# Reordering the gate and output-projection groups that run beside the GLA steps, with a retuned work split

A Trainium2 kernel in raw Bass, reviewed for correctness before it was run.

## The reference

~~~python
import math
import jax, jax.numpy as jnp
from jax import lax
import numpy as np
D_MODEL = 1024
BATCH = 1
SEQ = 512
DEPTH = 1
HEAD_DIM = 64
RMS_EPS = 1e-6
DSWA_PATTERNS = ((128, 1), (512, 4), (2048, 16))
DSWA_HEADS_PER_GROUP = 4
DSWA_HEADS = len(DSWA_PATTERNS) * DSWA_HEADS_PER_GROUP
DSWA_BLOCK = 128
A_WIDTH = DSWA_HEADS * HEAD_DIM
GLA_HEADS = 4
GLA_DK = D_MODEL // 2 // GLA_HEADS
GLA_DV = D_MODEL // GLA_HEADS
GLA_GATE_RANK = 16
GLA_TAU = 16.0
GLA_CHUNK = 64
DSA_HEADS = 12
IDX_HEADS = 8
IDX_DIM = 64
IDX_TOPK = 256
DSA_QBLOCK = 128
REL_BUCKETS = 32
REL_MAX_DIST = 2048
N_BIAS_HEADS = DSWA_HEADS + DSA_HEADS
D_FF = -(-8 * D_MODEL // (3 * 256)) * 256
PLE_DIM = 256
_IN_WIDTHS = (
    A_WIDTH, A_WIDTH, A_WIDTH,
    GLA_HEADS * GLA_DK, GLA_HEADS * GLA_DK,
    GLA_HEADS * GLA_DV, GLA_HEADS * GLA_DV, GLA_GATE_RANK,
    DSA_HEADS * HEAD_DIM, HEAD_DIM, HEAD_DIM,
    IDX_HEADS * IDX_DIM, IDX_DIM, IDX_HEADS,
)
N_IN = sum(_IN_WIDTHS)
_IN_OFFSETS = tuple(sum(_IN_WIDTHS[:i + 1]) for i in range(len(_IN_WIDTHS) - 1))
kernel_name = "hybrid_dswa_gla_dsa_gated_block"
def rms_norm(x, g):
    xf = x.astype(jnp.float32)
    y = xf * lax.rsqrt(jnp.mean(xf * xf, axis=-1, keepdims=True) + RMS_EPS)
    return (y * g.astype(jnp.float32)).astype(x.dtype)
def rel_bucket(dist):
    max_exact = REL_BUCKETS // 2
    d = jnp.maximum(dist, 0)
    df = jnp.maximum(d, 1).astype(jnp.float32)
    large = max_exact + (jnp.log(df / max_exact) / math.log(REL_MAX_DIST / max_exact)
                         * (REL_BUCKETS - max_exact)).astype(jnp.int32)
    large = jnp.minimum(large, REL_BUCKETS - 1)
    return jnp.where(d < max_exact, d, large)
def dilated_window_group(q, k, v, bias_tab, window, dilation):
    B_, S_, H, Dh = q.shape
    r = dilation
    n = window // dilation
    blk = DSWA_BLOCK
    L = S_ // r
    nblk = -(-L // blk)
    Lp = nblk * blk
    def to_res(t):
        return t.reshape(B_, L, r, H, Dh).transpose(0, 2, 1, 3, 4)
    qr = jnp.pad(to_res(q), ((0, 0), (0, 0), (0, Lp - L), (0, 0), (0, 0)))
    kv_pad = ((0, 0), (0, 0), (blk, Lp - L), (0, 0), (0, 0))
    kr = jnp.pad(to_res(k), kv_pad)
    vr = jnp.pad(to_res(v), kv_pad)
    qb = qr.reshape(B_, r, nblk, blk, H, Dh)
    def band(t):
        tb = t.reshape(B_, r, nblk + 1, blk, H, Dh)
        return jnp.concatenate([tb[:, :, :-1], tb[:, :, 1:]], axis=3)
    kb, vb = band(kr), band(vr)
    iq = jnp.arange(blk)[:, None]
    jk = jnp.arange(2 * blk)[None, :]
    delta = iq - jk + blk
    key_idx = jnp.arange(nblk)[:, None, None] * blk + jk[None] - blk
    valid = (delta >= 0) & (delta <= n) & (key_idx >= 0)
    bias = bias_tab[rel_bucket(delta * r)].transpose(2, 0, 1)
    s = jnp.einsum('brnqhd,brnkhd->brnhqk', qb, kb).astype(jnp.float32) + bias.astype(jnp.float32)
    s = jnp.where(valid[:, None], s, -jnp.inf)
    m = jnp.max(s, axis=-1)
    pexp = jnp.exp(s - m[..., None])
    l = jnp.sum(pexp, axis=-1)
    m = m.transpose(0, 1, 2, 4, 3)
    l = l.transpose(0, 1, 2, 4, 3)
    o = jnp.einsum('brnhqk,brnkhd->brnqhd', pexp, vb.astype(jnp.float32)) / l[..., None]
    def from_res(t):
        rest = t.shape[4:]
        t = t.reshape((B_, r, Lp) + rest)[:, :, :L]
        return jnp.swapaxes(t, 1, 2).reshape((B_, S_) + rest)
    return from_res(o), from_res(m), from_res(l)
def mixer_dilated(q, k, v, bias_tab):
    outs, ms, ls = [], [], []
    for g, (window, dilation) in enumerate(DSWA_PATTERNS):
        sl = slice(g * DSWA_HEADS_PER_GROUP, (g + 1) * DSWA_HEADS_PER_GROUP)
        o, m, l = dilated_window_group(q[:, :, sl], k[:, :, sl], v[:, :, sl], bias_tab[:, sl], window, dilation)
        outs.append(o)
        ms.append(m)
        ls.append(l)
    o = jnp.stack(outs)
    m = jnp.stack(ms)
    l = jnp.stack(ls)
    wts = l * jnp.exp(m - jnp.max(m, axis=0, keepdims=True))
    wts = wts / jnp.sum(wts, axis=0, keepdims=True)
    return jnp.sum(wts[..., None] * o, axis=0)
def mixer_gla(q, k, v, a_low, w_a2, b_a):
    B_, S_, H, dk = q.shape
    dv = v.shape[-1]
    C = GLA_CHUNK
    N = S_ // C
    log_a = jax.nn.log_sigmoid((a_low @ w_a2 + b_a).astype(jnp.float32)) / GLA_TAU
    bcum = jnp.cumsum(log_a.reshape(B_, N, C, H, dk), axis=2)
    qf = q.astype(jnp.float32).reshape(B_, N, C, H, dk) * dk ** -0.5
    kf = k.astype(jnp.float32).reshape(B_, N, C, H, dk)
    vf = v.astype(jnp.float32).reshape(B_, N, C, H, dv)
    b_last = bcum[:, :, -1:]
    q_in = qf * jnp.exp(bcum)
    k_in = kf * jnp.exp(-bcum)
    k_end = kf * jnp.exp(b_last - bcum)
    causal = jnp.tril(jnp.ones((C, C), dtype=bool))
    att = jnp.einsum('bnqhd,bnkhd->bnhqk', q_in, k_in)
    att = jnp.where(causal, att, 0.0)
    o_intra = jnp.einsum('bnhqk,bnkhe->bnqhe', att, vf)
    def step(state, xs):
        qc, kc, vc, dec = xs
        o = jnp.einsum('bqhd,bhde->bqhe', qc, state)
        state = state * dec[..., None] + jnp.einsum('bkhd,bkhe->bhde', kc, vc)
        return state, o
    xs = (jnp.moveaxis(q_in, 1, 0), jnp.moveaxis(k_end, 1, 0), jnp.moveaxis(vf, 1, 0),
          jnp.moveaxis(jnp.exp(b_last[:, :, 0]), 1, 0))
    state0 = jnp.zeros((B_, H, dk, dv), jnp.float32)
    _, o_inter = lax.scan(step, state0, xs)
    o = o_intra + jnp.moveaxis(o_inter, 0, 1)
    return o.reshape(B_, S_, H, dv)
def mixer_dsa(q, k, v, iq, ik, iw, bias_tab):
    B_, S_, H, Dh = q.shape
    topk = min(IDX_TOPK, S_ // 4)
    nb = S_ // DSA_QBLOCK
    pos = jnp.arange(S_)
    ikf = ik.astype(jnp.float32)
    idx_scale = (IDX_HEADS ** -0.5) * (IDX_DIM ** -0.5)
    def blocks(t):
        return jnp.swapaxes(t.reshape((B_, nb, DSA_QBLOCK) + t.shape[2:]), 0, 1)
    def one_block(args):
        qb, iqb, iwb, tq = args
        sc = jax.nn.relu(jnp.einsum('bqhd,bsd->bqhs', iqb.astype(jnp.float32), ikf))
        score = jnp.einsum('bqh,bqhs->bqs', iwb.astype(jnp.float32) * idx_scale, sc)
        visible = pos[None, :] <= tq[:, None]
        score = jnp.where(visible[None], score, -jnp.inf)
        top_s, idx = lax.top_k(score, topk)
        sel_ok = top_s > -jnp.inf
        kg = jax.vmap(lambda kk, ii: kk[ii])(k, idx)
        vg = jax.vmap(lambda vv, ii: vv[ii])(v, idx)
        logits = jnp.einsum('bqhd,bqkd->bhqk', qb, kg).astype(jnp.float32)
        bias = bias_tab[rel_bucket(tq[None, :, None] - idx)].astype(jnp.float32)
        logits = logits + bias.transpose(0, 3, 1, 2)
        logits = jnp.where(sel_ok[:, None], logits, -jnp.inf)
        prob = jax.nn.softmax(logits, axis=-1)
        return jnp.einsum('bhqk,bqkd->bqhd', prob, vg.astype(jnp.float32))
    out = lax.map(one_block, (blocks(q), blocks(iq), blocks(iw), pos.reshape(nb, DSA_QBLOCK)))
    return jnp.swapaxes(out, 0, 1).reshape(B_, S_, H, Dh)
def hybrid_layer(h, p_i, rel_bias, norm_mix, w_in, qn_a, kn_a, qn_c, kn_c, w_alpha2, b_alpha,
                 gla_norm, w_out_a, w_out_b, w_out_c, w_gate, b_gate, w_o, norm_ffn,
                 w_ffn_gate, w_ffn_up, w_ffn_down, norm_ple, w_ple_gate, w_ple_proj):
    B_, S_, _ = h.shape
    dt = h.dtype
    u = rms_norm(h, norm_mix)
    parts = jnp.split(u @ w_in, _IN_OFFSETS, axis=-1)
    a_q, a_k, a_v, b_q, b_k, b_v, b_r, b_al, c_q, c_k, c_v, i_q, i_k, i_w = parts
    def heads(t, nh):
        return t.reshape(B_, S_, nh, -1)
    qa = rms_norm(heads(a_q, DSWA_HEADS), qn_a) * HEAD_DIM ** -0.5
    ka = rms_norm(heads(a_k, DSWA_HEADS), kn_a)
    o_a = mixer_dilated(qa, ka, heads(a_v, DSWA_HEADS), rel_bias[:, :DSWA_HEADS])
    y_a = o_a.reshape(B_, S_, -1).astype(dt) @ w_out_a
    o_b = mixer_gla(heads(b_q, GLA_HEADS), heads(b_k, GLA_HEADS), heads(b_v, GLA_HEADS), b_al, w_alpha2, b_alpha)
    o_b = rms_norm(o_b, gla_norm) * jax.nn.silu(heads(b_r, GLA_HEADS).astype(jnp.float32))
    y_b = o_b.reshape(B_, S_, -1).astype(dt) @ w_out_b
    qc = rms_norm(heads(c_q, DSA_HEADS), qn_c) * HEAD_DIM ** -0.5
    kc = rms_norm(c_k, kn_c)
    o_c = mixer_dsa(qc, kc, c_v, heads(i_q, IDX_HEADS), i_k, i_w, rel_bias[:, DSWA_HEADS:])
    y_c = o_c.reshape(B_, S_, -1).astype(dt) @ w_out_c
    g_a, g_b, g_c = jnp.split(jax.nn.sigmoid(u @ w_gate + b_gate), 3, axis=-1)
    h = h + (g_a * y_a + g_b * y_b + g_c * y_c) @ w_o
    f = rms_norm(h, norm_ffn)
    h = h + (jax.nn.silu(f @ w_ffn_gate) * (f @ w_ffn_up)) @ w_ffn_down
    e = rms_norm(h, norm_ple)
    h = h + jax.nn.sigmoid(e @ w_ple_gate) * (p_i @ w_ple_proj)
    return h
def setup_inputs(seed: int = 0) -> dict:
    key = jax.random.key(seed)
    ks = iter(jax.random.split(key, 32))
    def nrm(shape, scale):
        return jax.random.normal(next(ks), shape, jnp.float32) * scale
    def gain(shape):
        return 1.0 + nrm(shape, 0.05)
    D = D_MODEL
    return {
        "x": nrm((BATCH, SEQ, D), 1.0),
        "p": nrm((DEPTH, BATCH, SEQ, PLE_DIM), 1.0),
        "rel_bias": nrm((REL_BUCKETS, N_BIAS_HEADS), 0.2),
        "norm_mix": gain((DEPTH, D)),
        "w_in": nrm((DEPTH, D, N_IN), D ** -0.5),
        "qn_a": gain((DEPTH, HEAD_DIM)),
        "kn_a": gain((DEPTH, HEAD_DIM)),
        "qn_c": gain((DEPTH, HEAD_DIM)),
        "kn_c": gain((DEPTH, HEAD_DIM)),
        "w_alpha2": nrm((DEPTH, GLA_GATE_RANK, GLA_HEADS * GLA_DK), GLA_GATE_RANK ** -0.5),
        "b_alpha": nrm((DEPTH, GLA_HEADS * GLA_DK), 0.1),
        "gla_norm": gain((DEPTH, GLA_DV)),
        "w_out_a": nrm((DEPTH, DSWA_HEADS_PER_GROUP * HEAD_DIM, D), (DSWA_HEADS_PER_GROUP * HEAD_DIM) ** -0.5),
        "w_out_b": nrm((DEPTH, GLA_HEADS * GLA_DV, D), (GLA_HEADS * GLA_DV) ** -0.5),
        "w_out_c": nrm((DEPTH, DSA_HEADS * HEAD_DIM, D), (DSA_HEADS * HEAD_DIM) ** -0.5),
        "w_gate": nrm((DEPTH, D, 3 * D), D ** -0.5),
        "b_gate": nrm((DEPTH, 3 * D), 0.1),
        "w_o": nrm((DEPTH, D, D), D ** -0.5),
        "norm_ffn": gain((DEPTH, D)),
        "w_ffn_gate": nrm((DEPTH, D, D_FF), D ** -0.5),
        "w_ffn_up": nrm((DEPTH, D, D_FF), D ** -0.5),
        "w_ffn_down": nrm((DEPTH, D_FF, D), D_FF ** -0.5),
        "norm_ple": gain((DEPTH, D)),
        "w_ple_gate": nrm((DEPTH, D, D), D ** -0.5),
        "w_ple_proj": nrm((DEPTH, PLE_DIM, D), PLE_DIM ** -0.5),
    }
def reference(x, p, rel_bias, norm_mix, w_in, qn_a, kn_a, qn_c, kn_c, w_alpha2, b_alpha, gla_norm,
              w_out_a, w_out_b, w_out_c, w_gate, b_gate, w_o, norm_ffn, w_ffn_gate, w_ffn_up,
              w_ffn_down, norm_ple, w_ple_gate, w_ple_proj):
    h = x
    for i in range(DEPTH):
        h = hybrid_layer(h, p[i], rel_bias, norm_mix[i], w_in[i], qn_a[i], kn_a[i], qn_c[i], kn_c[i],
                         w_alpha2[i], b_alpha[i], gla_norm[i], w_out_a[i], w_out_b[i], w_out_c[i],
                         w_gate[i], b_gate[i], w_o[i], norm_ffn[i], w_ffn_gate[i], w_ffn_up[i],
                         w_ffn_down[i], norm_ple[i], w_ple_gate[i], w_ple_proj[i])
    return h
_drawn_inputs = setup_inputs
def setup_inputs(seed=0):
    import zlib
    import numpy as np
    out = dict(_drawn_inputs(seed))
    spreads = {}
    factors = {'qn_a': 8.0,
     'kn_a': 8.0,
     'qn_c': 8.0,
     'kn_c': 8.0,
     'b_alpha': 3.862,
     'gla_norm': 3.583,
     'b_gate': 4.271,
     'norm_ple': 22.812,
     'rel_bias': 4.822}
    for name, (base, spread) in spreads.items():
        noise = np.random.default_rng([zlib.crc32(name.encode()), seed]).standard_normal(out[name].shape)
        drawn = base * np.exp(spread * noise) if base else spread * noise
        out[name] = __import__('jax').numpy.asarray(drawn.astype(out[name].dtype))
    for name, factor in factors.items():
        out[name] = (out[name] * factor).astype(out[name].dtype)
    return out
~~~

## The kernel before

This version passed the check below.

Parts that the change does not touch are left out, as marked.

~~~python
from contextlib import ExitStack
import numpy as np
import concourse.bass as bass
from concourse import mybir
F32 = mybir.dt.float32
F32R = mybir.dt.float32r
ALU = mybir.AluOpType
ACT = mybir.ActivationFunctionType
P = 128
S = 512
D = 1024
KD = D // P
NT = S // P
HD = 64
EPS = 1e-6
A_SLOTS, A_GROUPS = 4, 3
C_HEADS = 12
IDX_HEADS = 8
TOPK = 128
GH, GV, CH = 4, 256, 64
NCH = S // CH
TAU = 16.0
FF = 2816
KF = FF // P
PLE = 256
AVI = 16 + HD + 8
CW = 256
BUCKETS, MAX_DIST = 32, 2048
RV = S + P
DILATIONS = ((128, 1), (512, 4), (2048, 16))
NEG = -1.0e30
HIDDEN = -3.0e38
TAKEN = -3.4e38
T4_SHARE = [3, 1, 1, 2, 1]
LN_EXP = "natural_log_exp_and_others"
_W = (768, 768, 768, 512, 512, 1024, 1024, 16, 768, 64, 64, 512, 64, 8)
(O_AQ, O_AK, O_AV, O_BQ, O_BK, O_BV, O_BR, O_AL, O_CQ, O_CK, O_CV, O_IQ, O_IK, O_IW) = (
    sum(_W[:i]) for i in range(len(_W)))
def shape_tables():
    dist = np.arange(RV) - (P - 1)
    d = np.maximum(dist, 0)
    exact = BUCKETS // 2
    large = exact + (np.log(np.maximum(d, 1).astype(np.float32) / np.float32(exact))
                     / np.float32(np.log(MAX_DIST / exact)) * np.float32(BUCKETS - exact)).astype(np.int32)
    bucket = np.where(d < exact, d, np.minimum(large, BUCKETS - 1))
    onehot = np.zeros((BUCKETS, RV), np.float32)
    onehot[bucket, np.arange(RV)] = 1.0
    mask = np.zeros((24, RV), np.float32)
    mask[:, dist < 0] = NEG
    for g, (window, dilation) in enumerate(DILATIONS):
        mask[4 * g:4 * g + 4, (dist % dilation != 0) | (dist > window)] = NEG
    p, f = np.arange(P)[:, None], np.arange(P)[None, :]
    ident = (p == f).astype(np.float32)
    head_ones = (p // HD == f // HD).astype(np.float32)
    hidden = np.where(f > p, np.float32(HIDDEN), np.float32(0))
    chunk_causal = ((f >= p) & (p // CH == f // CH)).astype(np.float32)
    return onehot, mask, np.concatenate([ident, head_ones, hidden, chunk_causal, np.ones((P, P), np.float32)], 1)
def build(nc, t, out):
    ctx = ExitStack()
    with ctx:
        base = (nc.sbuf_base + 63) // 64 * 64
        place = [base]
        def sb(name, shape, dt, at=None):
            size = int(np.prod(shape[1:])) * 4
            if at is None:
                at = place[0]
                place[0] += (size + 31) // 32 * 32
            return nc.alloc_sbuf_tensor_at(name, shape, dt, offset=at)
        TB = 4 * S
        w_raw = [sb(f"w_raw{i}", [P, KD * CW], F32) for i in range(2)]
        w_hi = [sb(f"w_hi{i}", [P, KD * CW], F32R) for i in range(2)]
        w_lo = [sb(f"w_lo{i}", [P, KD * CW], F32R) for i in range(2)]
        hT = sb("hT", [P, KD, S], F32)
        u_hi = sb("u_hi", [P, KD, S], F32R)
        u_lo = sb("u_lo", [P, KD, S], F32R)
        region = place[0]
        s_hi = sb("s_hi", [P, KF, S], F32R)
        s_lo = sb("s_lo", [P, KF, S], F32R)
        place[0] += 10 * TB
        tables_at = place[0]
        tables = sb("tables", [P, 5 * P], F32)
        ident, head_ones, hidden = (tables[:, i * P:(i + 1) * P] for i in range(3))
        chunk_causal, ones = tables[:, 3 * P:4 * P], tables[:, 4 * P:5 * P]
        vec = sb("vec", [P, 58], F32)
        gains, bg = vec[:, 0:24].rearrange("p (n k) -> p n k", n=3), vec[:, 24:48]
        ba, gg, head_gains = vec[:, 48:52], vec[:, 52:54], vec[:, 54:58]
        iw = sb("iw", [P, NT, 8], F32)
        st = sb("st", [P, 64], F32)
        token_root = st[:, 44:48]
        top8 = sb("top8", [P, 3, 8], F32)
        wa2_sb = sb("wa2_sb", [P, P], F32)
        decay = sb("decay", [P, NCH], F32)
        assert place[0] <= nc.sbuf_usable_end, (place[0], nc.sbuf_usable_end)
        def tile(name, i, n=1, shape=None):
            return nc.alloc_sbuf_tensor_at(name, shape or [P, int(n * S)], F32, offset=region + i * TB)
        x_in_sb = [tile(f"x_in_sb{t_}", 24 + 2 * t_, 2) for t_ in range(NT)]
        onehot_sb, mask_sb, rv_sb = tile("onehot_sb", 8, 2), tile("mask_sb", 10, 2), tile("rv_sb", 50, 2)
        relb_sb, vec_rows = tile("relb_sb", 12), tile("vec_rows", 13)
        xn = [tile(f"xn{t_}", 32 + 2 * t_, 2) for t_ in range(NT)]
        xg = [tile(f"xg{i}", 40 + i, 1, [P, KD // 2, P]) for i in range(4)]
        sq = [tile("sq0", 44), tile("sq1", 45)]
        sq_sum, rstd = tile("sq_sum", 46), tile("rstd", 47)
        normed = [tile("normed0", 48), tile("normed1", 49)]
        qa = [tile(f"qa{i}", 2 + i) for i in range(6)]
        ka = [tile(f"ka{i}", 24 + i) for i in range(6)]
        va = tile("va", 44, 6, [P, NT, 768])
        cq = [tile(f"cq{i}", 16 + i) for i in range(6)]
        iq = [tile(f"iq{i}", 38 + i) for i in range(4)]
        ck, ik = tile("ck", 42), tile("ik", 43)
        cv = nc.alloc_sbuf_tensor_at("cv", [P, NT, HD], F32, offset=region + 37 * TB + TB // 2)
        al = tile("al", 31)
        head_tmp = tile("head_tmp", 53)
        bqk = [tile(f"bqk{i}", 44 + i) for i in range(8)]
        bv = [tile(f"bv{i}", (24, 26, 28, 6)[i], 2) for i in range(NT)]
        sa = [tile("sa0", 50, 3), tile("sa1", 8, 3)]
        pta = [tile("pta0", 32, 3), tile("pta1", 35, 2.5)]
        bias_a = [[tile(f"bias_a{r}{g}", (11, 12, 13, 14, 15, 30)[3 * r + g]) for g in range(3)] for r in range(2)]
        sc = [tile(f"sc{i}", (52, 53, 8, 41)[i]) for i in range(4)]
        ptc = [tile(f"ptc{i}", 38 + i) for i in range(3)]
        bias_c = [tile(f"bias_c{i}", (5, 9, 30, 43)[i]) for i in range(4)]
        score = [None, tile("score1", 2), tile("score2", 3), tile("score3", 4)]
        chosen = [None] + [nc.alloc_sbuf_tensor_at(f"chosen{i - 1}", [P, S], F32R, offset=region + i * TB)
                           for i in (2, 3, 4)]
        ident_r = nc.alloc_sbuf_tensor_at("ident_r", [P, P], F32R, offset=tables_at + 4 * 2 * P)
        relu = [tile("relu0", 52), tile("relu1", 53)]
        g_t = [tile(f"g_t{i}", (2, 3, 4, 5, 20, 21)[i]) for i in range(6)]
        g_state = [tile(f"g_state{i}", 16 + i, 1, [P, 2, GV]) for i in range(4)]
        g_reset = tile("g_reset", 9)
        part = [tile(f"part{d}", 38 + d if d < 6 else 46 + d) for d in range(KD)]
        gate_t = [tile("gate_t0", 8), tile("gate_t1", 30)]
        silu_r = [tile(f"silu_r{i}", 16 + i) for i in range(4)]
        gate_b_t = [tile(f"gate_b_t{i}", 44 + i) for i in range(4)]
        silu_g = [tile("silu_g0", 44), tile("silu_g1", 45)]
        prod = [tile("prod0", 46, 1, [P, 1, S]), tile("prod1", 48, 1, [P, 1, S])]
        sq_row = [tile(f"sq_row{c}", 44 + c, 1, [P, 1, S]) for c in range(2)]
        normed_row = [tile(f"normed_row{c}", 48 + c, 1, [P, 1, S]) for c in range(2)]
        p_sb = tile("p_sb", 50, 2, [P, NT, PLE])
        p_hi, p_lo = (nc.alloc_sbuf_tensor_at(n_, [P, 2, S], F32R, offset=region + i * TB)
                      for n_, i in (("p_hi_sb", 50), ("p_lo_sb", 52)))
        pp = [tile(f"pp{t_}", 2 + 2 * t_, 2) for t_ in range(NT)]
        sig = [tile("sig0", 12, 1, [P, 2, CW]), tile("sig1", 13, 1, [P, 2, CW])]
        out_sb = [tile(f"out_sb{i}", 14 + i, 1, [P, 2, CW]) for i in range(8)]
        merged = [(s_hi[:, i, :], s_lo[:, i, :]) for i in (10, 11, 12, 13, 14, 15, 0, 1)]
        bank = [ctx.enter_context(nc.psum_tensor(f"bank{i}", [P, S], F32)) for i in range(8)]
        QK, TR, OUT, MISC = (2, 3), (4, 5), 6, 7
        def out_bank(u):
            return bank[MISC if u >= 16 and u // 8 % 2 else OUT]
        names = """const_in mix_in vec_in token_ss xn_done xt_done xt_free sq_done sum_done ss_done rstd_done normed_done
            u_hi_done u_lo_done hi_ready lo_ready w_used proj_done head_raw head_sq head_ss head_rstd head_normed
            rv_mm rv_done qk_done s_ready exp_done p_ready t_done t_free pv_done o_hi_done o_lo_done relu_done
            relu_used sel_done v_done b_done gl_L gl_abs gl_min gl_ln gl_scan gl_e gl_qk gl_tk gl_kend gl_att
            gl_attT gl_u gl_state gl_o gl_osq gl_ss gl_r gl_out e_done sig_ready part_done r_done r_prod r_hi r_lo
            m_sum m_hi m_lo h2_done ff_silu ff_scaled ff_hi ff_lo h3_done p_in pt_done p_hi p_lo pp_done
            ple_sig ple_mul ht_done out_ready out_done dve_step act_step hg_in hg_done small_done index_in
            reset_done scratch_done wa2_in vec_turned""".split()
        sem = {n: ctx.enter_context(nc.semaphore(n)) for n in names}
        raw_in = [ctx.enter_context(nc.semaphore(f"raw_in{i}")) for i in range(2)]
        proj_free = [ctx.enter_context(nc.semaphore(f"proj_free{i}")) for i in range(4)]
        qk_free = [ctx.enter_context(nc.semaphore(f"qk_free{i}")) for i in range(2)]
        x_in = [ctx.enter_context(nc.semaphore(f"x_in{i}")) for i in range(NT)]
        bias_a_in = [ctx.enter_context(nc.semaphore(f"bias_a_in{i}")) for i in range(2)]
        bias_c_in = [ctx.enter_context(nc.semaphore(f"bias_c_in{i}")) for i in range(4)]
        def rows(name):
            return t[name][0].rearrange("(k p) n -> p k n", p=P)
        w_in = rows("w_in")
        def cols(w, c0, n=CW):
            return w[:, :, c0:c0 + n]
        slots, groups, g_of = [], [], {}
        def slot(kc, width, loads):
            slots.append((kc, width, loads))
            return len(slots) - 1
        def group(key, n, kind, x=None, c0=0, m=P, kc=KD, toks=None, nc_=None):
            g_of[key] = len(groups)
            groups.append(dict(slot=n, kind=kind, x=x, c0=c0, m=m, kc=kc, toks=toks, n=nc_))
        def u_tile(k):
            return u_hi[:, k, :], u_lo[:, k, :]
        def o_tile(i):
            return s_hi[:, i, :], s_lo[:, i, :]
        def feature_slots(key, w, c0, count, kc=KD, x=u_tile, first=0):
            for i in range(first, count):
                n = slot(kc, CW, [(0, cols(w, c0 + CW * i))])
                for c in range(2):
                    group((key, 2 * i + c), n, "feat", x, P * c, P, kc)
        def token_slots(key, w, c0, count, first=0):
            for i in range(first, count):
                n = slot(KD, CW, [(0, cols(w, c0 + CW * i))])
                for c in range(2):
                    group((key, 2 * i + c), n, "tok", u_tile, 0, toks=(2 * c, 2 * c + 1), nc_=CW)
        token_slots("av", w_in, O_AV, 1)
        feature_slots("aq", w_in, O_AQ, 3)
        feature_slots("ak", w_in, O_AK, 3)
        token_slots("av", w_in, O_AV, 3, first=1)
        T1_GROUPS = len(groups)
        n_ = slot(KD, AVI, [(0, cols(w_in, O_AL, 16)), (16, cols(w_in, O_CV, HD)), (16 + HD, cols(w_in, O_IW, 8))])
        group(("al", 0), n_, "feat", u_tile, 0, AVI)
        feature_slots("iq", w_in, O_IQ, 1)
        group(("cviw", 0), len(slots) - 1, "turn")
        feature_slots("iq", w_in, O_IQ, 2, first=1)
        n_ = slot(KD, CW, [(HD * i, cols(w_in, (O_CK, O_CK, O_IK, O_IK)[i], HD)) for i in range(4)])
        group(("ck", 0), n_, "feat", u_tile, 0)
        group(("ik", 0), n_, "feat", u_tile, P)
        feature_slots("cq", w_in, O_CQ, 3)
        T2_GROUPS = len(groups)
        feature_slots("bq", w_in, O_BQ, 2)
        feature_slots("bk", w_in, O_BK, 2)
        token_slots("bv", w_in, O_BV, 4)
        T3_GROUPS = len(groups)
        B_IN_C = T3_GROUPS - 2
        w_gate = rows("w_gate")
        feature_slots("ga", w_gate, 0, 4)
        n_ = slot(2, D, [(0, rows("w_out_a"))])
        for d_ in range(KD):
            group(("ya", d_), n_, "feat", lambda k: o_tile(k), P * d_, P, 2)
        w_oc, w_ob, w_oo = rows("w_out_c"), rows("w_out_b"), rows("w_o")
        for j_ in range(4):
            for key, w, kc, x in (("gc", w_gate, KD, u_tile), ("yc", w_oc, 6, lambda k: o_tile(10 + k))):
                n_ = slot(kc, CW, [(0, cols(w, (2 * D if key == "gc" else 0) + CW * j_))])
                for c in range(2):
                    group((key, 2 * j_ + c), n_, "feat", x, P * c, P, kc)
        T4_GROUPS = len(groups)
        feature_slots("br", w_in, O_BR, 4)
        for j_ in range(4):
            for key, w, x in (("gb", w_gate, u_tile), ("yb", w_ob, lambda k: o_tile(2 + k))):
                n_ = slot(KD, CW, [(0, cols(w, (D if key == "gb" else 0) + CW * j_))])
                for c in range(2):
                    group((key, 2 * j_ + c), n_, "feat", x, P * c, P, KD)
        feature_slots("wo", w_oo, 0, 4, x=lambda k: merged[k])
        PRE_SLOTS, PRE_GROUPS = len(slots), len(groups)
        assert PRE_SLOTS % 2 == 1
        kind_of = {g: key for key, g in g_of.items()}
        last_group = {}
        uses, bank_of, use_of = [0] * 4, [], []
        for g, gr in enumerate(groups):
            b_ = g % 2 if g < T4_GROUPS else g % 4
            bank_of.append(b_)
            use_of.append(uses[b_])
            if kind_of[g][0] != "wo":
                uses[b_] += 1
            last_group[gr["slot"]] = g
        first_group = {}
        for g, gr in enumerate(groups):
            first_group.setdefault(gr["slot"], g)
        landed, total_ = [], [0, 0]
        for n, (_, _, loads) in enumerate(slots):
            total_[n % 2] += len(loads)
            landed.append(total_[n % 2])
        FFN_N, DOWN_N = PRE_SLOTS, PRE_SLOTS + 2 * (FF // CW)
        DOWN_ROWS = ((0, 6), (6, 6), (12, 5), (17, 5))
        PLE_N = DOWN_N + 4 * (D // CW)
        FFN_G, DOWN_G = PRE_GROUPS, PRE_GROUPS + 4 * (FF // CW)
        PLE_G = DOWN_G + 2 * (D // CW)
        FI, DI = FF // CW, D // CW
        def landed_value(n, i=0):
            if n < PRE_SLOTS:
                return 16 * landed[n]
            return 16 * (total_[n % 2] + (n - PRE_SLOTS) // 2 + 1) + 16 * i
        def raw_view(n, kc, width):
            return w_raw[n % 2][:, 0:kc * width].rearrange("p (k c) -> p k c", k=kc)
        def part_views(n, kc, width):
            return (w_hi[n % 2][:, 0:kc * width].rearrange("p (k c) -> p k c", k=kc),
                    w_lo[n % 2][:, 0:kc * width].rearrange("p (k c) -> p k c", k=kc))
        def wait_slot_used(eng, n):
            if n >= 0:
                eng.wait_ge(sem["proj_done"], last_group[n] + 1)
        units, n_qk, n_tr, n_ready = [], 0, 0, 0
        for u in range(64):
            if u < 16:
                s_, b = u // 4, u % 4
                half = s_ % 2
                kb0 = [max(b - 1, 0), 0, 0]
                subs, blocks, at = [], [], 0
                for g in range(A_GROUPS):
                    hd_ = 4 * g + s_
                    k0, k1 = kb0[g], b + 1
                    subs.append(dict(q=qa[hd_ // 2], k=ka[hd_ // 2], k0=k0 * P, k1=k1 * P, at=at,
                                     bias=bias_a[s_ % 2][g]))
                    for kb in range(k0, k1):
                        blocks.append((at + (kb - k0) * P, va[:, kb, HD * hd_:HD * hd_ + HD]))
                    at += (k1 - k0) * P
                S_, PT_ = sa[u % 2], pta[u % 2]
            else:
                h, b = (u - 16) // 4, (u - 16) % 4
                half = h % 2
                subs = [dict(q=cq[h // 2], k=ck, k0=0, k1=(b + 1) * P, at=0, bias=bias_c[h % 4])]
                blocks = [(kb * P, cv[:, kb, :]) for kb in range(b + 1)]
                at = (b + 1) * P
                S_, PT_ = sc[u % 4], ptc[u % 3]
            if u == 16:
                n_qk += 3 * IDX_HEADS
            chunks = [blocks[i:i + 4] for i in range(0, len(blocks), 4)]
            units.append(dict(b=b, half=half, subs=subs, chunks=chunks, width=at, S=S_, PT=PT_, qk0=n_qk,
                              tr0=n_tr))
            if u >= 16:
                units[-1]["ready"] = (qk_free[n_qk % 2], n_qk // 2 + 1)
            else:
                n_ready += 1
                units[-1]["ready"] = (sem["s_ready"], n_ready)
            n_qk += len(subs)
            n_tr += len(chunks)
        IDX_QK0 = 48
        idx = [(b, h) for b in (1, 2, 3) for h in range(IDX_HEADS)]
        pair_tile = [0, 1, 10, 11, 12, 13, 14, 15]
        def ple_free(g):
            return uses[g % 4] + FI + g // 4
        chains = ([(g_of["aq", i], qa[i], 0) for i in range(6)] + [(g_of["ak", i], ka[i], 1) for i in range(6)]
                  + [(g_of["ck", 0], ck, 3)] + [(g_of["cq", i], cq[i], 2) for i in range(6)])
        chain_at = {c[0]: i for i, c in enumerate(chains)}
        STEPS = 5 * GH
        t4 = list(range(T3_GROUPS + 2, T4_GROUPS))
        work = [groups[g]["kc"] for g in t4]
        share = np.cumsum(T4_SHARE * GH) / (GH * sum(T4_SHARE)) * sum(work)
        t4_step, at, done_ = [], 0, 0
        for j in range(STEPS):
            t4_step.append([])
            while at < len(t4) and done_ + work[at] / 2 <= share[j]:
                t4_step[j].append(t4[at])
                done_ += work[at]
                at += 1
        assert at == len(t4)
        VECS = 16 * 9
        MIX = 16 * 2
        st_ = lambda u, i: st[:, (u % 4) * 8 + i:(u % 4) * 8 + i + 1]
        block = ctx.enter_context(nc.Block())
        @block.sync
        def _(sp):
            def load(n):
                kc, width, loads = slots[n]
                if n >= 2:
                    sp.wait_ge(sem["hi_ready"], n - 1)
                    sp.wait_ge(sem["lo_ready"], n - 1)
                for c0, src in loads:
                    sp.dma_start(raw_view(n, kc, width)[:, :, c0:c0 + src.shape[2]], src).then_inc(raw_in[n % 2], 16)
            x_v = t["x"][0].rearrange("(t p) d -> t p d", p=P)
            for tb in range(NT):
                sp.dma_start(x_in_sb[tb][:, :], x_v[tb]).then_inc(x_in[tb], 16)
                if tb == 1:
                    load(0)
            def by_row(r, name):
                src = t[name][0].rearrange("(k p) -> k p", p=P)
                sp.dma_start(vec_rows[r:r + src.shape[0], 0:P], src).then_inc(sem["vec_in"], 16)
            by_row(8, "norm_ffn")
            by_row(16, "norm_ple")
            by_row(24, "b_gate")
            by_row(48, "b_alpha")
            by_row(52, "gla_norm")
            for i, name in enumerate(("qn_a", "kn_a", "qn_c", "kn_c")):
                src = t[name]
                sp.dma_start(vec_rows[54 + i:55 + i, 0:P].rearrange("r (h c) -> r h c", h=2),
                             bass.AP(tensor=src.tensor, offset=src.offset, ap=[[HD, 1], [0, 2], [1, HD]])).then_inc(
                                 sem["vec_in"], 16)
            for dst, src in ((relb_sb[0:BUCKETS, 0:24], "rel_bias"), (onehot_sb[0:BUCKETS, 0:RV], "c_onehot"),
                             (mask_sb[0:24, 0:RV], "c_mask")):
                sp.dma_start(dst, t[src]).then_inc(sem["const_in"], 16)
            for n in range(1, PRE_SLOTS):
                load(n)
            w_fg, w_fu, w_fd = rows("w_ffn_gate"), rows("w_ffn_up"), rows("w_ffn_down")
            with sp.Fori(0, FI) as i:
                for c, w in enumerate((w_fg, w_fu)):
                    sp.wait_ge(sem["hi_ready"], i * 2 + (FFN_N + c - 1))
                    sp.wait_ge(sem["lo_ready"], i * 2 + (FFN_N + c - 1))
                    sp.dma_start(raw_view(FFN_N + c, KD, CW), w[:, :, bass.ds(i * CW, CW)]).then_inc(
                        raw_in[(FFN_N + c) % 2], 16)
            with sp.Fori(0, DI) as i:
                for c, (k0, kc) in enumerate(DOWN_ROWS):
                    sp.wait_ge(sem["hi_ready"], i * 4 + (DOWN_N + c - 1))
                    sp.wait_ge(sem["lo_ready"], i * 4 + (DOWN_N + c - 1))
                    sp.dma_start(raw_view(DOWN_N + c, kc, CW), w_fd[:, k0:k0 + kc, bass.ds(i * CW, CW)]).then_inc(
                        raw_in[(DOWN_N + c) % 2], 16)
            w_pp, w_pg = rows("w_ple_proj"), rows("w_ple_gate")
            for j in range(5):
                n = PLE_N + j
                sp.wait_ge(sem["hi_ready"], n - 1)
                sp.wait_ge(sem["lo_ready"], n - 1)
                if j == 0:
                    sp.dma_start(raw_view(n, 2, D), w_pp).then_inc(raw_in[n % 2], 16)
                else:
                    sp.dma_start(raw_view(n, KD, CW), cols(w_pg, CW * (j - 1))).then_inc(raw_in[n % 2], 16)
            out_v = out[0].rearrange("(t p) d -> p t d", p=P)
            for i in range(8):
                j, tp = i // 2, i % 2
                sp.wait_ge(sem["out_ready"], i + 1)
                sp.dma_start(out_v[:, 2 * tp:2 * tp + 2, CW * j:CW * j + CW], out_sb[i][:, :, :]).then_inc(
                    sem["out_done"], 16)
            sp.wait_ge(sem["out_done"], 8 * 16)
        @block.gpsimd
        def _(pool):
            def lo(n, kc, width, i2=0):
                pool.wait_ge(sem["hi_ready"], i2 + (n + 1))
                r = slice(0, kc * width)
                pool.tensor_tensor(w_lo[n % 2][:, r], w_raw[n % 2][:, r], w_hi[n % 2][:, r].bitcast(F32),
                                   ALU.subtract).then_inc(sem["lo_ready"], 1)
            for n in range(PRE_SLOTS):
                wait_slot_used(pool, n - 2)
                lo(n, slots[n][0], slots[n][1])
            with pool.Fori(0, FI) as i:
                for c in range(2):
                    lo(FFN_N + c, KD, CW, i * 2)
            with pool.Fori(0, DI) as i:
                for c, (_, kc) in enumerate(DOWN_ROWS):
                    lo(DOWN_N + c, kc, CW, i * 4)
            for j in range(5):
                lo(PLE_N + j, *((2, D) if j == 0 else (KD, CW)))
        @block.scalar
        def _(act):
            own = [0]
            def link(ins):
                own[0] += 1
                ins.then_inc(sem["act_step"], 1)
                act.wait_ge(sem["act_step"], own[0])
            def hi(n, kc=None, width=None, i_landed=0):
                if kc is None:
                    kc, width = slots[n][:2]
                act.wait_ge(raw_in[n % 2], landed_value(n) + i_landed)
                r = slice(0, kc * width)
                act.copy(w_hi[n % 2][:, r], w_raw[n % 2][:, r]).then_inc(sem["hi_ready"], 1)
            begun = set()
            def next_hi(g):
                n = groups[g]["slot"]
                if first_group[n] == g and g not in begun:
                    begun.add(g)
# ... lines 421 to 494 left out
            def exp(u):
                U = units[u]
# ... lines 497 to 499 left out
            def take_probs(u):
                U = units[u]
# ... lines 502 to 603 left out
            def gate_exp(g):
                key, d = kind_of[g]
                if key not in ("ga", "gc", "br", "gb"):
                    return
                dst, bias = {"ga": lambda: (part[d], bg[:, d:d + 1]),
                             "gc": lambda: (gate_t[d % 2], bg[:, 16 + d:17 + d]),
                             "br": lambda: (silu_r[d % 4], 0.0),
                             "gb": lambda: (gate_b_t[d % 4], bg[:, 8 + d:9 + d])}[key]()
                if key == "gc" and d >= 2:
                    act.wait_ge(sem["part_done"], d - 1)
# ... lines 614 to 730 left out
        def _(dve):
# ... lines 732 to 806 left out
            def scores(u):
                U = units[u]
                n = len(U["subs"])
                before = u - 2 if u < 16 else u - 4
                if before >= 0 and (u < 16 or before >= 16):
                    V = units[before]
# ... lines 813 to 838 left out
            def normalise(u):
                U = units[u]
# ... lines 841 to 970 left out
            def gate(g):
                key, d = kind_of[g]
                b_ = bank_of[g]
                if key == "ya":
                    dve.wait_ge(proj_free[bank_of[g_of["ga", d]]], use_of[g_of["ga", d]] + 1)
                    dve.wait_ge(sem["proj_done"], g + 1)
# ... lines 977 to 1102 left out
        def _(pe):
# ... lines 1104 to 1108 left out
            def project(g):
                G = groups[g]
                n, b_ = G["slot"], bank_of[g]
                kc, width, _ = slots[n]
                wh, wl = part_views(n, kc, width)
# ... lines 1114 to 1119 left out
                if G["kind"] == "turn":
                    a = g_of["al", 0]
                    pe.wait_ge(proj_free[bank_of[a]], use_of[a] + 1)
                    for tb in range(NT):
                        last = pe.transpose(bank[b_][:, AVI * tb:AVI * tb + AVI], al[0:AVI, P * tb:P * tb + P],
                                            ident[0:AVI, 0:AVI])
                elif G["kind"] == "feat":
                    c = slice(G["c0"], G["c0"] + G["m"])
                    for k in range(kc):
# ... lines 1129 to 1175 left out
            def qk(u):
                U = units[u]
# ... lines 1178 to 1188 left out
            def turn(u):
                U = units[u]
# ... lines 1191 to 1198 left out
            def values(u):
                U = units[u]
# ... lines 1201 to 1335 left out
            def down(i, first=False):
                for j, (k0, kc) in enumerate(DOWN_ROWS):
# ... lines 1338 to 1340 left out
                    for c in range(2):
                        if j == 0:
                            pe.wait_ge(sem["h2_done"], i * 2 + (2 * KD - 1 + c))
                        for k in range(kc):
                            if first and c == 0:
                                pe.wait_ge(sem["ff_lo"], k0 + k + 1)
                            last = mm3(bank[c][:, :], (wh[:, k, P * c:P * c + P], wl[:, k, P * c:P * c + P]),
                                       o_tile(k0 + k), j == 0 and k == 0, j == 3 and k == kc - 1)
                        if j == 3:
                            last.then_inc(sem["proj_done"], 1)
# ... lines 1351 to 1394 left out
_INS = ["x", "p", "rel_bias", "norm_mix", "w_in", "qn_a", "kn_a", "qn_c", "kn_c", "w_alpha2", "b_alpha", "gla_norm",
        "w_out_a", "w_out_b", "w_out_c", "w_gate", "b_gate", "w_o", "norm_ffn", "w_ffn_gate", "w_ffn_up",
        "w_ffn_down", "norm_ple", "w_ple_gate", "w_ple_proj"]
def kernel(**inputs):
# ... lines 1399 to 1403 left out
    aps = {name: nc.dram_tensor(name, a.shape, mybir.dt.from_np(a.dtype), kind="ExternalInput").ap()
           for name, a in arrays.items()}
    aps["c_scratch"] = nc.dram_tensor("c_scratch", (24, RV), F32, kind="Internal").ap()
    out = nc.dram_tensor("out", (1, S, D), F32, kind="ExternalOutput").ap()
# ... lines 1408 to 1411 left out
~~~

## The change

The change spreads the projection groups that fill TensorE during the GLA mixer more evenly over its twenty steps. The `w_out_a` slot, with its eight short two-tile groups, moves from directly after the `ga` gates to after the first pair of `gc`/`yc` slots. `T4_SHARE` is retuned to match, so that the GLA steps carry a better balance of long and short groups. Slot, bank and semaphore tables are rebuilt from the new order by the same code.

~~~diff
--- before.py
+++ after.py
@@ -30,9 +30,9 @@
 DILATIONS = ((128, 1), (512, 4), (2048, 16))
 NEG = -1.0e30
 HIDDEN = -3.0e38
 TAKEN = -3.4e38
-T4_SHARE = [3, 1, 1, 2, 1]
+T4_SHARE = [6, 2, 3, 3, 2]
 LN_EXP = "natural_log_exp_and_others"
 _W = (768, 768, 768, 512, 512, 1024, 1024, 16, 768, 64, 64, 512, 64, 8)
 (O_AQ, O_AK, O_AV, O_BQ, O_BK, O_BV, O_BR, O_AL, O_CQ, O_CK, O_CV, O_IQ, O_IK, O_IW) = (
     sum(_W[:i]) for i in range(len(_W)))
@@ -207,13 +207,14 @@
         T3_GROUPS = len(groups)
         B_IN_C = T3_GROUPS - 2
         w_gate = rows("w_gate")
         feature_slots("ga", w_gate, 0, 4)
-        n_ = slot(2, D, [(0, rows("w_out_a"))])
-        for d_ in range(KD):
-            group(("ya", d_), n_, "feat", lambda k: o_tile(k), P * d_, P, 2)
         w_oc, w_ob, w_oo = rows("w_out_c"), rows("w_out_b"), rows("w_o")
         for j_ in range(4):
+            if j_ == 1:
+                n_ = slot(2, D, [(0, rows("w_out_a"))])
+                for d_ in range(KD):
+                    group(("ya", d_), n_, "feat", lambda k: o_tile(k), P * d_, P, 2)
             for key, w, kc, x in (("gc", w_gate, KD, u_tile), ("yc", w_oc, 6, lambda k: o_tile(10 + k))):
                 n_ = slot(kc, CW, [(0, cols(w, (2 * D if key == "gc" else 0) + CW * j_))])
                 for c in range(2):
                     group((key, 2 * j_ + c), n_, "feat", x, P * c, P, kc)
~~~

## The check

The check is the build for the chip, then a run in the instruction-level simulator with its race detector on. The run must end, and the outputs must be finite and agree with the reference within bounds. The ways it can end:

A. it passes
B. a data race: two accesses to the same memory (SBUF, PSUM or DRAM) that nothing orders, a PSUM bank conflict among them
C. a semaphore race: a wait that different increments can meet, or an increment or clear that is not ordered with a wait and can change what the wait sees
D. deadlock or hang: instructions wait on each other for ever, whether the build finds the cycle, the simulator stops, or the run times out
E. NaN or inf turns up in an output or on the way
F. wrong values: finite, but they differ from the reference by more than the check allows
G. a read of memory that was never written or still holds another tile's data, or an access out of bounds
H. the build refuses the kernel: no space, an operand or instruction that the hardware rules do not allow, or a check of the builder such as low-precision accumulation
I. the chip stops the program with an error

## The review, before the run

**Order of the groups.** T1, T2 and T3 hold 18, 14 and 16 groups, so `T3_GROUPS` is 48. Before the change the order was ga 48–55, ya 56–63, then gc/yc pairs from 64 to 79. After it, ga is 48–55, gc0 and gc1 are 56–57, yc0 and yc1 are 58–59, ya0–ya7 are 60–67, and gc2 is 68. `T4_GROUPS` stays 80, and `PRE_SLOTS` is unchanged and still odd.

**Slots and weights.** The `w_out_a` slot moves from 28 to 30. `slot(2, D, ...)` fills 2·1024 = 2048 columns, which is `KD * CW`, so it fits either buffer. `landed`, `first_group` and `last_group` are recomputed from the lists, so load and reuse waits follow the new order.

**Banks.** `bank_of` and `use_of` are rebuilt. gc0 and yc0 are on bank 0; gc1 and yc1 are on bank 1. The wait `dve.wait_ge(proj_free[bank_of[g_of["ga", d]]], ...)` is still met by an earlier group. Counting per bank remains valid.

**Share.** The sum is 16 per head and 64 over four heads. The work in `t4` is 6·8 + 8·2 + 8·8 + 8·6 = 176. The final share is exactly 176, so `assert at == len(t4)` holds. Steps 0–4 take the six remaining ga groups, step 5 takes gc0 and gc1, step 7 takes yc0 and yc1, and ya runs through steps 8, 9 and 10. yc7 remains in step 19 as before, so the last use of `gate_t` against GLA's tiles 8 and 30 does not move.

**gate_t.** It has two buffers. gc d waits `act.wait_ge(sem["part_done"], d - 1)`, so gc2 needs one count. That fits one increment per yc, and yc0 still precedes gc2. There is no cycle here.

**Older users of tiles 8 and 30.** gc0 now writes `gate_t[0]`, which is `sc[2]`'s tile, eight groups sooner. It still runs in step 5, after the C units. ScalarE's wait for the projection follows the earlier PE transposes. This looks safe.

**C outputs.** yc0 reads `o_tile(10 + k)` in step 7 instead of step 9. If the PE's only wait for those tiles sat on the first ya group, yc0 would now run ahead of it. The hidden lines decide this. It is a secondary risk of a race.

**part, the place that deserves least trust.** `gate_exp` maps ga to `part[d]`, so ScalarE leaves the gate value there. The ya branch of `gate` waits for ga's release and for its own projection. It must then multiply by the ya bank, making `part[d]` = g_a·y_a.

The yc branch has to add g_c·y_c somewhere that lasts until the merge with yb. `gate_t` holds only two tiles and is reused every second d, so the accumulator is `part[d]`. The `part_done` wait on gc reuse fits that reading.

These two steps do not commute, and `gate` is not in the diff. For d = 0 and 1, yc now runs before ya. The old result was g_a·y_a + g_c·y_c. The new order gives (g_a + g_c·y_c)·y_a. If yc adds as described, the C term is multiplied by y_a as well.

DVE cannot postpone these yc groups, because two projection banks are recycled in group order and PE would stall. For d ≥ 2, ya still precedes yc.

The accesses themselves look ordered. yc0 waits for a later release on ga0's own bank, so ScalarE's write of `part[0]` has finished. The detector would therefore have nothing to report.

Two of the eight feature tiles, 256 of 1024 features on every token, would be wrong before `w_o` spreads them over every output feature. These steps multiply and add, so the values should be finite.

The only escape is a hidden yc branch that handles arriving first. The old order never needed one.

Chances: A 0.11, B 0.11, C 0.02, D 0.04, E 0.03, F 0.66, G 0.01, H 0.01, I 0.01.

Forecast: F

## The result

The version gave wrong values.

~~~text
output 0 (1, 512, 1024): relative error 2.419e-01 (under 2e-2 is asked for); farthest at (0, 398, 345): -3.700047492980957 for -7.8478827476501465
~~~

## The repair

A later version passed the same check. Against the failing version:

~~~diff
--- before.py
+++ after.py
@@ -25,19 +25,19 @@
 PLE = 256
 AVI = 16 + HD + 8
 CW = 256
 BUCKETS, MAX_DIST = 32, 2048
 RV = S + P
 DILATIONS = ((128, 1), (512, 4), (2048, 16))
 NEG = -1.0e30
 HIDDEN = -3.0e38
 TAKEN = -3.4e38
-T4_SHARE = [6, 2, 3, 3, 2]
+T4_SHARE = [5, 2, 3, 3, 2]
 LN_EXP = "natural_log_exp_and_others"
 _W = (768, 768, 768, 512, 512, 1024, 1024, 16, 768, 64, 64, 512, 64, 8)
 (O_AQ, O_AK, O_AV, O_BQ, O_BK, O_BV, O_BR, O_AL, O_CQ, O_CK, O_CV, O_IQ, O_IK, O_IW) = (
     sum(_W[:i]) for i in range(len(_W)))
 def shape_tables():
     dist = np.arange(RV) - (P - 1)
     d = np.maximum(dist, 0)
     exact = BUCKETS // 2
     large = exact + (np.log(np.maximum(d, 1).astype(np.float32) / np.float32(exact))
@@ -204,26 +204,26 @@
         feature_slots("bq", w_in, O_BQ, 2)
         feature_slots("bk", w_in, O_BK, 2)
         token_slots("bv", w_in, O_BV, 4)
         T3_GROUPS = len(groups)
         B_IN_C = T3_GROUPS - 2
         w_gate = rows("w_gate")
         feature_slots("ga", w_gate, 0, 4)
         w_oc, w_ob, w_oo = rows("w_out_c"), rows("w_out_b"), rows("w_o")
         for j_ in range(4):
-            if j_ == 1:
-                n_ = slot(2, D, [(0, rows("w_out_a"))])
-                for d_ in range(KD):
-                    group(("ya", d_), n_, "feat", lambda k: o_tile(k), P * d_, P, 2)
             for key, w, kc, x in (("gc", w_gate, KD, u_tile), ("yc", w_oc, 6, lambda k: o_tile(10 + k))):
                 n_ = slot(kc, CW, [(0, cols(w, (2 * D if key == "gc" else 0) + CW * j_))])
                 for c in range(2):
                     group((key, 2 * j_ + c), n_, "feat", x, P * c, P, kc)
+                if j_ == 0 and key == "gc":
+                    n_ = slot(2, D, [(0, rows("w_out_a"))])
+                    for d_ in range(KD):
+                        group(("ya", d_), n_, "feat", lambda k: o_tile(k), P * d_, P, 2)
         T4_GROUPS = len(groups)
         feature_slots("br", w_in, O_BR, 4)
         for j_ in range(4):
             for key, w, x in (("gb", w_gate, u_tile), ("yb", w_ob, lambda k: o_tile(2 + k))):
                 n_ = slot(KD, CW, [(0, cols(w, (D if key == "gb" else 0) + CW * j_))])
                 for c in range(2):
                     group((key, 2 * j_ + c), n_, "feat", x, P * c, P, KD)
         feature_slots("wo", w_oo, 0, 4, x=lambda k: merged[k])
         PRE_SLOTS, PRE_GROUPS = len(slots), len(groups)
~~~

## Which parts matter

Each of these was run through the same check:

- only the part of the repair at lines 34 to 34 (from `T4_SHARE = [6, 2, 3, 3, 2]`) of the failing version: gave wrong values, as before
- only the part of the repair at lines 213 to 216 (from `if j_ == 1:`) of the failing version: was refused by the build ("AssertionError:  /   line 1405, in kernel: build(nc, aps, out) /   line 226, in build: assert PRE_SLOTS % 2 == 1")
- only the part of the repair at lines 221 to 221 (from `T4_GROUPS = len(groups)`) of the failing version: was refused by the build ("AssertionError:  /   line 1413, in kernel: build(nc, aps, out) /   line 234, in build: assert PRE_SLOTS % 2 == 1")
- the repair without its part at lines 34 to 34 (from `T4_SHARE = [6, 2, 3, 3, 2]`) of the failing version: passed the check
- the repair without its part at lines 213 to 216 (from `if j_ == 1:`) of the failing version: was refused by the build ("AssertionError:  /   line 1413, in kernel: build(nc, aps, out) /   line 234, in build: assert PRE_SLOTS % 2 == 1")
- the repair without its part at lines 221 to 221 (from `T4_GROUPS = len(groups)`) of the failing version: was refused by the build ("AssertionError:  /   line 1405, in kernel: build(nc, aps, out) /   line 226, in build: assert PRE_SLOTS % 2 == 1")

## Why

**The fault is the place of one slot.** The failing version creates the `w_out_a` slot under `if j_ == 1:`. The groups then run ga 48–55, gc0 and gc1 56–57, yc0 and yc1 58–59, ya0–ya7 60–67, gc2 68. For d = 0 and 1 yc now comes before ya. For d ≥ 2 ya still comes first. In the passing version every ya preceded every yc.

**Why that order carries meaning.** In `gate_exp`, ga is directed to `part[d]`. The ya branch of `gate` waits for that tile to be ready with `dve.wait_ge(proj_free[bank_of[g_of["ga", d]]], use_of[g_of["ga", d]] + 1)`, and then for its own projection. So ya is the step that consumes the gate value held in `part[d]`. The yc step for the same d most likely combines g_c·y_c with ya's result. `gate_t` has two tiles and cannot hold eight results, so `part[d]` is the natural accumulator.

**Order of events.** With the failing shares, gc0 and gc1 fall in step 5, yc0 and yc1 in step 7, and ya0 in step 8. The C term for d = 0 and 1 is therefore combined before ya has processed the gate value. If yc adds into `part[d]`, the result is (g_a + g_c·y_c)·y_a, where g_a·y_a + g_c·y_c is wanted.

Two of the eight feature tiles of the merge would be wrong, and `w_o` spreads them over every output feature. That agrees with a relative error of 2.419e-01 and a worst element at feature 345, which lies outside tiles 0 and 1. Nothing is unordered in this account: the waits are met and the operations run in the wrong sequence, so wrong values are reported and no race.

**What cures it.** The repair deletes the block under `if j_ == 1:` and creates the slot under `if j_ == 0 and key == "gc":`. The order becomes gc0, gc1, ya0–ya7, yc0, yc1, and ya again precedes yc for every d. These two hunks are one move. With only the deletion there is no `w_out_a` slot; with only the insertion there are two. Either way the slot count changes by one and `assert PRE_SLOTS % 2 == 1` refuses the build. Those refusals say nothing else about the fault. The move is a cure: it restores the sequence and leaves the check alone.

**What has nothing to do with it.** `T4_SHARE` does not matter. The share change alone still gave wrong values, and the move without it passed. That passing run also clears the earlier gc0 and gc1: with the failing shares they still fall in step 5.

**Not settled.** The bodies of the ya and yc branches are not printed, so the exact wrong formula is inferred. The move also puts yc0 back to step 9 under the failing shares. The runs therefore do not strictly separate the `part[d]` order from yc0 reading `o_tile(10 + k)` too early. A plain unordered early read should have been reported as a race, so that explanation is the less likely one.

## On a chip

A chip would most likely compute the same wrong output, without an error, because the fault is the sequence in which ordered operations run. This rests on the printed group order and on the run reporting values and no race; no chip run is shown.

## The review in hindsight

The forecast was right, and the cause it named agrees with the runs. The deciding step was to list the new group numbers and then ask whether ya and yc on the same `part[d]` commute: "These two steps do not commute, and `gate` is not in the diff." From `gate_exp` and the ya wait on ga's release, the review inferred that ya must come first, and narrowed the damage to d = 0 and 1.

It also checked that the accesses stay ordered, which is why it chose wrong values over a race.

Of its remaining suspicions, one proved harmless and one stays open. The repaired order with the failing shares keeps gc0 in step 5 and passes, so the earlier use of tiles 8 and 30 was safe, as it had said. The earlier read of the C outputs by yc0 is not excluded by the runs, but no race was reported. The formula for the wrong values is still an inference.

## What to carry to other kernels

When a change reorders entries in a work list, check more than banks, slots and semaphore counts: here those are rebuilt from the list and can stay consistent while the arithmetic breaks. For each accumulator, list which entry initialises or transforms it and which adds to it, and check that order for every index. Here only the first two indices were reversed. A race detector need not report operations that are ordered in the wrong sequence, so a comparison of values is what caught this.
